# A change to a kernel

A Trainium2 kernel in Tile. Each change is traced through the code before it is run; then its result is given, and at the end why.

## The inputs

From the reference program:

~~~python
D_MODEL = 1024
BATCH = 1
SEQ = 512
DEPTH = 1
DEC_BATCH = 8
DEC_SEQ = 8
PAST_LEN = 4096
PAGE_SIZE = 128
N_MEM = 256
CONV_WIDTH = 3
D_CONV = D_MODEL
RWKV_HEAD = 64
RWKV_HEADS = D_MODEL // RWKV_HEAD
D_RWKV = RWKV_HEADS * RWKV_HEAD
DECAY_LORA = 64
ICL_LORA = 64
MEM_HEADS = 4
MEM_HEAD_DIM = D_MODEL // MEM_HEADS
D_MEM = MEM_HEADS * MEM_HEAD_DIM
N_BRANCH = 3
D_SHIFT = 3 * D_RWKV + DECAY_LORA + ICL_LORA
D_IN = 4 * D_CONV + D_SHIFT + D_RWKV + 2 * D_MEM + N_BRANCH * D_MODEL
NORM_EPS = 1e-6
GN_EPS = RWKV_HEAD * 1e-5
kernel_name = 'hybrid_shortconv_rwkv7_memxattn_step'
_first_inputs = setup_inputs
_narrow_inputs = setup_inputs
~~~

The reference program's inputs, by name, type and shape:

~~~text
x_prompt: float32 [1, 512, 1024]
x_sample: float32 [8, 8, 1024]
mem_prompt: float32 [1, 256, 1024]
cache_mem_k: float32 [1, 8, 256, 4, 256]
cache_mem_v: float32 [1, 8, 256, 4, 256]
state_conv: float32 [1, 8, 2, 1024]
state_shift: float32 [1, 8, 3200]
state_wkv: float32 [1, 8, 16, 64, 64]
norm_in: float32 [1, 1024]
w_in: float32 [1, 1024, 13440]
conv_w: float32 [1, 3, 1024]
conv_b: float32 [1, 1024]
shift_mu: float32 [1, 3200]
decay_w0: float32 [1, 1024]
decay_up: float32 [1, 64, 1024]
icl_a0: float32 [1, 1024]
icl_up: float32 [1, 64, 1024]
k_k: float32 [1, 1024]
k_a: float32 [1, 1024]
r_k: float32 [1, 16, 64]
ln_x_g: float32 [1, 1024]
ln_x_b: float32 [1, 1024]
norm_mem: float32 [1, 1024]
w_mem_kv: float32 [1, 1024, 2048]
w_branch: float32 [1, 3, 1024, 1024]
w_out: float32 [1, 1024, 1024]
norm_final: float32 [1024]
~~~

## The kernel

This version passes the check below. Parts that the changes do not touch are left out, as marked.

~~~python
from contextlib import ExitStack
import numpy as np
import concourse.bass as bass
import concourse.tile as tile
from concourse import mybir
from concourse._compat import with_exitstack
F32 = mybir.dt.float32
F32R = mybir.dt.float32r
AF = mybir.ActivationFunctionType
ALU = mybir.AluOpType
AX = mybir.AxisListType
PSUM = bass.MemoryType.PSUM
DRAM = bass.MemoryType.DRAM
TICK = [0]
KBUF = (7, 9)
KB = 2
WARM = 12
XS = (2, 3, 5, 6)
AH = 3
LK = 1
XL2 = 4
MLAG = 51
XLAG = 19
CB = 2
MANUAL = {mybir.EngineType.PE}
T = 576
HT = 288
CD = float(np.exp(-0.5))
PCOL = {}
# ... lines 30 to 35 left out
NPAR = _n
CCOL = {}
# ... lines 38 to 41 left out
NCONST = _n
WH, WB, WC, WG, WP, WGR, WQ, WGM, WM = 0, 8, 16, 24, 32, 57, 65, 73, (81, 89, 97)
def v3(t):
    return t.rearrange("p (h t) -> p h t", h=2)
def pr(t):
    return v3(t)[:, :, 0:256]
def sm(t):
    return v3(t)[:, :, 256:288]
def cs(c):
    return slice(c * 64, c * 64 + 64)
def c9(t):
    return t.rearrange("p (c t) -> p c t", t=64)
def f2(t, c):
    return t[:, c].rearrange("p n t -> p (n t)")
PARTS = ((slice(0, 256), 256), (slice(256, 576), 320))
@with_exitstack
def hybrid_step(ctx, tc, x_nat, x_t, mem_t, w_in, w_br, w_mk, w_mv, w_o, kc, vc, swkv,
# ... lines 59 to 61 left out
    V, S, G, TE, DMA = (nc.vector, nc.scalar, nc.gpsimd, nc.tensor, nc.sync)
    def tt(e, out, a, b, op):
        e.tensor_tensor(out=out, in0=a, in1=b, op=op)
    def stt(out, a, s, b, op0, op1):
        V.scalar_tensor_tensor(out=out, in0=a, scalar=s, in1=b, op0=op0, op1=op1)
    def act(out, in_, f=AF.Copy, **k):
        S.activation(out, in_, f, **k)
    ctx.enter_context(tc.manual_schedule(engines=MANUAL))
    cst = ctx.enter_context(tc.tile_pool(name="cst", bufs=1))
    wp = ctx.enter_context(tc.tile_pool(name="wp", bufs=2))
    keep = ctx.enter_context(tc.tile_pool(name="keep", bufs=1))
    drp = ctx.enter_context(tc.tile_pool(name="drp", bufs=2, space=DRAM))
    pm = ctx.enter_context(tc.tile_pool(name="pm", bufs=2, space=PSUM))
    psd = ctx.enter_context(tc.tile_pool(name="psd", bufs=2, space=PSUM))
    pch = ctx.enter_context(tc.tile_pool(name="pch", bufs=1, space=PSUM))
    NC1 = CCOL["init"][0]
    idt = cst.tile([128, 128], F32, name="idt")
    NX = NC1 - 128
    con = cst.tile([128, NX + 200 + 128 + T // 2], F32, name="con", tag="cx")
    par = cst.tile([128, NPAR], F32, name="par")
    DMA.dma_start(out=par, in_=par_d)
    def cc(n):
        a, b = CCOL[n]
        return con[:, a - 128:b - 128]
    def pc(n, j):
        a = PCOL[n][0] + j
        return par[:, a:a + 1]
    def pcs(n):
        a, b = PCOL[n]
        return par[:, a:b]
# ... lines 92 to 94 left out
    nhalf = cst.tile([128, 16], F32, name="nhalf")
# ... lines 96 to 100 left out
    omm = cst.tile([128, 25], F32, name="omm")
    V.tensor_scalar(omm, pcs("mu"), -1.0, 1.0, op0=ALU.mult, op1=ALU.add)
    w0h = cst.tile([128, 16], F32, name="w0h")
    a, b = PCOL["w0"][0], PCOL["a0"][1]
    V.tensor_scalar(w0h, par[:, a:b], 0.5, None, op0=ALU.mult)
    kah = cst.tile([128, 16], F32, name="kah")
    V.tensor_scalar(kah[:, 0:8], pcs("k_a"), 0.5, None, op0=ALU.mult)
    V.tensor_scalar(kah[:, 8:16], pcs("k_a"), -0.5, 1.0, op0=ALU.mult, op1=ALU.add)
    cvo = cst.tile([128, 8, 18], F32, name="cvo")
    sho = cst.tile([128, 25, 9], F32, name="sho")
    xh = keep.tile([128, 8, T], F32R, name="xh", tag="s1")
    xl = keep.tile([128, 8, T], F32R, name="xl", tag="s2")
    def inv_rms(tr, ntok, half, pool, ones, lags, out):
        nt = (ntok + 127) // 128
        sq = pool.tile([128, ntok], F32, name="sq")
        for k in range(8):
            t = pool.tile([128, ntok], F32, name="xn", bufs=2)
            act(sq if k == 0 else t, tr[k], AF.Square)
            if k:
                tt(V, sq, sq, t, ALU.add)
        yield lags[0]
        z = psd.tile([128, 512], F32, name="s")
        ss = pool.tile([128, nt], F32, name="ss")
        rs = pool.tile([128, nt], F32, name="rs%d" % nt)
        for i in range(nt):
            n = min(128, ntok - i * 128)
            TE.matmul(z[0:n, i:i + 1], sq[:, i * 128:i * 128 + n], ones[:, 0:1], start=True, stop=True)
        nf = ntok // 128
        for q in (slice(0, nf), slice(nf, nt))[:1 + (nt > nf)]:
            n = 128 if q.start == 0 else ntok - nf * 128
            V.tensor_scalar(ss[0:n, q], z[0:n, q], 1.0 / 1024, 1e-6, op0=ALU.mult, op1=ALU.add)
            tt(G, rs[0:n, q], ss[0:n, q], nhalf[0:n, q], ALU.pow)
        dgs = []
        for i in range(nt):
            n = min(128, ntok - i * 128)
            dg = pool.tile([128, 128], F32, name="dg%d" % i)
            V.tensor_scalar(dg[0:n], ident[0:n], rs[0:n, i:i + 1], None, op0=ALU.mult)
            dgs.append(dg)
        yield lags[1]
        bc = [pch.tile([128, 512], F32, name=n) for n in "co"[:ntok // half]]
        for i in range(nt):
            n = min(128, ntok - i * 128)
            t0 = i * 128
            while t0 < i * 128 + n:
                h = t0 // half
                t1 = min(i * 128 + n, (h + 1) * half)
                TE.matmul(bc[h][:, t0 - h * half:t1 - h * half], ones[0:n],
                          dgs[i][0:n, t0 - i * 128:t1 - i * 128], start=True, stop=True)
                t0 = t1
        out += [rs, bc]
    lw = [cst.tile([128, 1024], F32R, name="lw%d" % i) for i in range(2)]
    up, dn = slice(0, 64), slice(64, 128)
    def stacks(out, a, b):
        act(out[0][up], a[up])
        act(out[1][dn], a[dn])
        act(out[0][dn], b[dn])
        act(out[1][up], b[up])
    def lora_weights(pool):
        for i in range(2):
            cols = slice(512 * i, 512 * i + 512)
            a, b = (pool.tile([128, 512], F32, name="lt", bufs=4) for _ in range(2))
            DMA.dma_start(out=a, in_=lora_d[:, cols])
            DMA.dma_start(out=b[up], in_=lora_d[dn, cols])
            DMA.dma_start(out=b[dn], in_=lora_d[up, cols])
            stacks([w[:, cols] for w in lw], a, b)
            for o, q in ((0, dn), (1, up)):
                tt(V, lw[o][q, cols], b[q], lw[o][q, cols].bitcast(F32), ALU.subtract)
    lo_eng = [G]
    nload = [0]
    def wload(src, pool=wp, bufs=(3, 3)):
        out = []
        for i in range(2):
            w = pool.tile([128, 512], F32, name="w", bufs=bufs[0])
            DMA.dma_start(out=w, in_=src[:, i * 512:i * 512 + 512])
            h = pool.tile([128, 512], F32R, name="wh", bufs=bufs[1])
            l = pool.tile([128, 512], F32R, name="wl", bufs=bufs[1])
            act(h, w)
            tt(lo_eng[nload[0] % len(lo_eng)], l, w, h.bitcast(F32), ALU.subtract)
            nload[0] += 1
            out.append((h, l))
        return out
    def mm(src, rh=None, rl=None, n=HT, ps=None, parts=None):
        rh, rl = (xh, xl) if rh is None else (rh, rl)
        if parts is None:
            parts = wload(src.rearrange("p k f -> p (k f)"))
        nh = 1 if n == 256 else 2
        if ps is None:
            ps = pm.tile([128, 2, 512], F32, name="m")
        for k in range(8):
            h, l = parts[k // 4]
            f = slice(k % 4 * 128, k % 4 * 128 + 128)
            for i, (a, b) in enumerate(((h, rh), (h, rl), (l, rh))):
                for hf in range(nh):
                    TE.matmul(ps[:, hf, :n], a[:, f], b[:, k, hf * n:hf * n + n],
                              start=(k == 0 and i == 0), stop=(k == 7 and i == 2))
                if nh == 2 or i:
                    yield
        return ps
    def m3(ps):
        return ps[:, :, 0:HT]
    class Lane:
        def __init__(self):
            self.q, self.cur, self.wait = [], None, 0
        def busy(self):
            return self.cur is not None or bool(self.q)
        def step(self):
            if self.wait > 0:
                self.wait -= 1
                return
            if self.cur is None:
                if not self.q:
                    return
                self.cur = self.q.pop(0)
            try:
                self.wait = next(self.cur) or 0
            except StopIteration:
                self.cur, self.wait = None, 0
    chain_lane, post_lane, prep_lane, inv_lane, mrg_lane = (Lane() for _ in range(5))
    lanes = [chain_lane, post_lane, mrg_lane, inv_lane, prep_lane]
    def drive(main):
        for _ in main:
            TICK[0] += 1
            for ln in lanes:
                ln.step()
    SLOTS = ("s3", "s3c", "s3d", "s3b")
    with tc.tile_pool(name="xi", bufs=1) as xi:
        mtr = xi.tile([128, 8, 256], F32, name="mtr")
        trs = [keep.tile([128, 2, T], F32, name="tr", tag=t) for t in SLOTS]
        tr = [trs[k // 2][:, k % 2, :] for k in range(8)]
        ones = xi.tile([128, 128], F32, name="ones")
        V.memset(ones, 1.0)
        mh = xi.tile([128, 8, 256], F32R, name="mh")
        ml = xi.tile([128, 8, 256], F32R, name="ml")
        def mem():
            for k in range(8):
                g = pc("norm_mem", k)
                act(mh[:, k, :], mtr[:, k, :], scale=g)
                stt(ml[:, k, :], mtr[:, k, :], g, mh[:, k, :].bitcast(F32), ALU.mult, ALU.subtract)
        mrs, xrs = [], []
        kst = keep.tile([128, 8, 256], F32, name="kst", tag="s4")
        bcs = xi.tile([128, 256], F32, name="bcs")
        def mem_rms():
            yield from inv_rms([mtr[:, k, :] for k in range(8)], 256, 256, xi, ones, (MLAG, 8), mrs)
            act(bcs, mrs[1][0][:, 0:256])
        def norm_x():
            yield from inv_rms(tr, T, HT, xi, ones, (XLAG, XL2), xrs)
            for k in range(8):
                xn = xi.tile([128, T], F32, name="xn", bufs=2)
                for h in range(2):
                    stt(v3(xn)[:, h], v3(tr[k])[:, h], pc("norm_in", k), xrs[1][h][:, 0:HT], ALU.mult, ALU.mult)
                act(xh[:, k, :], xn)
                tt(V, xl[:, k, :], xn, xh[:, k, :].bitcast(F32), ALU.subtract)
        def kout(j, ps):
            while not mrs:
                yield 0
            tt(V, kst[:, j, :], ps[:, j % 2, 0:256], bcs, ALU.mult)
            if j % 4 == 3:
                S.dma_start(out=o_mk[j - 3:j + 1].rearrange("j p m -> p j m"), in_=kst[:, j - 3:j + 1, :])
        def ahead(n):
            if n < 8:
                nxt.append(wload(w_mk[n].rearrange("p k f -> p (k f)"), xi, KBUF))
            elif n < 16:
                nxt.append(wload(w_mv[n - 8], xi, KBUF))
        nxt = []
        def load_x(j):
            for i in range(4):
                if XS[i] == j:
                    DMA.dma_start(out=trs[i], in_=x_t[:, 2 * i:2 * i + 2])
                    if i == 3:
                        prep_lane.q.append(norm_x())
        def kv():
            z = psd.tile([128, 512], F32, name="s")
# ... lines 273 to 283 left out
            for j in range(8):
                if j % 2 == 0:
                    ps = pm.tile([128, 2, 512], F32, name="m")
# ... lines 287 to 290 left out
            pv = [pm.tile([128, 2, 512], F32, name="m") for _ in range(2)]
# ... lines 292 to 308 left out
            for t in range(2):
                st = xi.tile([128, 1024], F32, name="vst")
# ... lines 311 to 317 left out
    def slots(tag, n):
        t = keep.tile([128, n, T], F32, name="t" + tag, tag=tag)
        return [t[:, j, :] for j in range(n)]
    yc = sum((slots(t, 2) for t in SLOTS[:3]), [])
    orw = slots("s4", 7)
    el = ctx.enter_context(tc.tile_pool(name="el", bufs=1, reuse_waits="tile"))
    def etile(tag, dt=F32, **k):
        return el.tile([128, T], dt, name="e" + tag, tag=tag, **k)
    EARLY = [(i, j) for i in (2, 1) for j in range(8)]
    gates = {}
    QT = ("r", "k", "A", "B", "C", "D", "E1", "F")
    qt = []
    def queries():
        for j in range(8):
            ps = yield from mm(w_in[WQ + j])
            t = etile(QT[j])
            act(v3(t), m3(ps), scale=1.0 / 16)
            qt.append(t)
            yield "tile"
    with ExitStack() as rctx:
        shf = rctx.enter_context(tc.tile_pool(name="shf", bufs=1, reuse_waits="tile"))
        rw = rctx.enter_context(tc.tile_pool(name="rw", bufs=2, reuse_waits="tile"))
        cvp = rctx.enter_context(tc.tile_pool(name="cvp", bufs=1, reuse_waits="tile"))
        def shift(ps, idx, out, flat=True):
            E = shf.tile([128, 513 + 72], F32, name="E", tag="E")
# ... lines 343 to 365 left out
        def conv(j):
            U = cvp.tile([128, 514 + 80], F32, name="U")
# ... lines 368 to 371 left out
            c = cvp.tile([128, T], F32, name="c")
# ... lines 373 to 386 left out
            def up(i):
                return U[:, i:i + 512].rearrange("p (h t) -> p h t", h=2)
            def us(i, hf):
                return Us[:, 4 * hf:4 * hf + 4, i:i + 8]
            def ys(hf):
                return v3(y)[:, hf, 256:288].rearrange("p (b t) -> p b t", t=8)
            cb = pc("conv_b", j)
# ... lines 394 to 405 left out
            th = cvp.tile([128, T], F32, name="c")
# ... lines 407 to 410 left out
        def early_gates():
            for i, j in EARLY:
                ps = yield from mm(w_in[WM[i] + j])
                t = cvp.tile([128, T], F32, name="c")
                act(v3(t), m3(ps), AF.Tanh, scale=0.5)
                d = gates[i, j] = drp.tile([128, T], F32, name="gate%d%d" % (i, j), bufs=1)
                S.dma_start(out=d, in_=t)
                yield "tile"
        lxt = keep.tile([128, 2, T], F32R, name="lx", tag="s3b")
        lx = [lxt[:, i, :] for i in range(2)]
        xlo = [keep.tile([128, T], F32R, name="xlo", tag="s4b"),
               rw.tile([128, T], F32R, name="xlo1", bufs=1)]
        blkr = rw.tile([128, 128], F32R, name="blkr", bufs=1)
        def lora():
            act(blkr, cc("blk"))
            ps = yield from mm(w_in[WP + 24])
            lor, swp = etile("A"), etile("B")
            shift(ps, 24, lor)
            act(lor[up], lor[up], AF.Tanh)
            S.dma_start(out=swp[dn], in_=lor[up])
            S.dma_start(out=swp[up], in_=lor[dn])
            stacks(lx, lor, swp)
            for o, (a, b) in enumerate(((lor, swp), (swp, lor))):
                tt(V, xlo[o][up], a[up], lx[o][up].bitcast(F32), ALU.subtract)
                tt(V, xlo[o][dn], b[dn], lx[o][dn].bitcast(F32), ALU.subtract)
        sb = rw.tile([128, 2, 128], F32, name="sb", bufs=1)
        G.memset(sb, 0.0)
        zini = rw.tile([108, 352], F32, name="zini", bufs=1)
        S.dma_start(out=zini, in_=const_d[0:108, NC1:NC1 + 352])
        osb = []
        for i in range(2):
            t = rw.tile([128, 5, 2, 64], F32, name="osb%d" % i, bufs=1)
# ... lines 443 to 445 left out
        def stile():
            return psd.tile([128, 512], F32, name="s")
# ... lines 448 to 452 left out
        HOPU = 7
        HOP = 7
        READY = 92
        def proj(p, i):
            ps = yield from mm(w_in[WP + 8 * i + p])
            if i < 2:
                t = etile("rk"[i])
                shift(ps, 8 * i + p, t)
            else:
                t = fvas[p]
                shift(ps, 8 * i + p, t[:, :, 0, :], flat=False)
            got[p, i] = t
        got, fvas = {}, {}
        def prep(p):
            r, k = got[p, 0], got[p, 1]
            fs = slice(p * 128, p * 128 + 128)
            A = etile("A")
            B = etile("B")
            C = etile("C")
            D = etile("D")
            E1 = etile("E1")
            F = etile("F")
            R = etile("R")
# ... lines 476 to 499 left out
            rn = rw.tile([128, 9, 2], F32, name="rn", bufs=3)
# ... lines 501 to 509 left out
            fkb = rw.tile([128, 9, 2, 64], F32, name="fkb", bufs=2)
            fva = fvas[p] = rw.tile([128, 9, 3, 64], F32, name="fva", bufs=2)
# ... lines 512 to 516 left out
            pcl = rw.tile([128, 16], F32, name="pcl")
# ... lines 518 to 520 left out
            def ar(c):
                return fva[:, c, 1:3, :].rearrange("p n t -> p (n t)")
            msk = rw.tile([128, 2, 9, 128], F32, name="msk")
# ... lines 524 to 545 left out
            scr = drp.tile([36, 32, 32], F32, name="scr")
            sco = drp.tile([36, 33, 32], F32, name="sco")
# ... lines 548 to 554 left out
            nin = rw.tile([108, 32, 32], F32, name="nin", bufs=1)
# ... lines 556 to 562 left out
            eh, el_ = etile("R", F32R), etile("A", F32R)
# ... lines 564 to 579 left out
        def invert(p, msk, mu_, nin, sco, fkb, fva, pcl, rn):
            yield 28
            zp = pch.tile([128, 512], F32, name="c")
            Z = zp[0:108, 0:352].rearrange("p (m k) -> p m k", k=32)
            tmp = rw.tile([108, 11 * 32], F32, name="tmp", bufs=1)
# ... lines 585 to 602 left out
        def merge(p, msk, fkb, fva, pcl, rn, ready):
# ... lines 604 to 606 left out
            def move(g):
# ... lines 608 to 610 left out
                t = rw.tile([128, 4, 128], F32, name="chk%d" % g, bufs=1)
# ... lines 612 to 618 left out
                t = rw.tile([128, 4, 128], F32, name="vu%d" % g, bufs=1)
# ... lines 620 to 622 left out
            def chunk_rows(out, z, cl):
                act(out[0:64], z[0:64])
                n = cl.stop - cl.start
                tt(V, out[64:128].rearrange("p c (h t) -> p c h t", h=2),
                   z[64:128].rearrange("p c (h t) -> p c h t", h=2),
                   rn[64:128, cl, :].unsqueeze(3).to_broadcast([64, n, 2, 64]), ALU.mult)
            def wy(cl):
# ... lines 630 to 632 left out
                def heads(z, h):
                    return z[hr[h], 0:64 * n].rearrange("p (c t) -> p c t", c=n)
# ... lines 635 to 639 left out
                yt = el.tile([128, n, 128], F32, name="yt", tag="v", bufs=2)
# ... lines 641 to 658 left out
            rws = rw.tile([128, 2, 64], F32, name="rws", bufs=1)
# ... lines 660 to 664 left out
            t1 = el.tile([128, 16, 32], F32, name="t1", tag="v", bufs=2)
# ... lines 666 to 668 left out
            z = stile()
            def group(u):
                q, n = 32 * (u % 4), 32 * (u // 4)
                return z[q:q + 32, n:n + 32]
# ... lines 673 to 698 left out
            t = rw.tile([128, 2, 128], F32, name="chs", bufs=1)
# ... lines 700 to 709 left out
        def chain(p, msk, fva, chk, vu, ys, rws, pcl):
            zsb = rw.tile([128, 2, 64], F32, name="zsb", bufs=1)
            def sample_s0():
                z = stile()
                z3 = z[:, 0:128].rearrange("p (n t) -> p n t", n=2)
                for b in range(8):
                    for h in range(2):
                        rows = slice(64 * h, 64 * h + 64)
                        TE.matmul(z3[rows, :, 8 * b:8 * b + 8], S0[rows, cs(b)], rws[rows, :, 8 * b:8 * b + 8],
                                  start=True, stop=True)
                act(zsb, z3)
            ob = osb[p % 2]
            for c in range(9):
                while ys[c] is None:
                    yield 0
                if c == 4:
                    while snew[0] < p:
                        yield 0
                    S0 = rw.tile([128, 512], F32, name="S0", bufs=1)
# ... lines 729 to 736 left out
                if c == g0:
                    po = pch.tile([128, 512], F32, name="o")
# ... lines 739 to 754 left out
                if c < 8:
                    ps = po[:, 256 + (c - g0) * 128:384 + (c - g0) * 128]
                    TE.matmul(ps, chk[c], vu[c], start=(c == 0), stop=(c % 2 == 1), skip_group_check=True)
                    for h in range(2):
# ... lines 759 to 761 left out
                        if c:
                            stt(d, b, pcl[rows, c:c + 1], d, ALU.mult, ALU.add)
                        else:
                            V.tensor_scalar(d, b, pcl[rows, c:c + 1], None, op0=ALU.mult)
                if last:
                    for q in range(n):
# ... lines 768 to 770 left out
            for h in range(2):
                rows = slice(64 * h, 64 * h + 64)
                S.dma_start(out=o_wp[p, rows, :], in_=sb[rows, 0, h * 64:h * 64 + 64])
            done[0] = p + 1
            post_lane.q.append(post(p, S0, vu[8], chk[8], pcl))
        def post(p, S0, vu8, chk8, pcl):
            ms = [rw.tile([128, 8, 64], F32, name="mb", tag="mb", bufs=1),
                  el.tile([128, 8, 64], F32, name="mb1", tag="v", bufs=2)]
# ... lines 779 to 782 left out
            for h in range(2):
                TE.matmul(z[64 * h:64 * h + 64], chk8[:, h * 64:h * 64 + 64], ms[h].rearrange("p b v -> p (b v)"),
                          start=True, stop=True)
            tt(V, S0, z, S0, ALU.add)
            snew[0] = p + 1
            tt(G, S0.rearrange("p (b v) -> p b v", b=8), S0.rearrange("p (b v) -> p b v", b=8),
# ... lines 789 to 792 left out
            st = rw.tile([128, 3, 10], F32, name="st", bufs=1)
            V.tensor_reduce(st[:, 0, :], of, axis=AX.X, op=ALU.add)
            V.tensor_scalar(st[:, 0, :], st[:, 0, :], 1.0 / 64, None, op0=ALU.mult)
            tt(G, of, of, st[:, 0, :].unsqueeze(2).to_broadcast([128, 10, 64]), ALU.subtract)
            yield 1
            sq = rw.tile([128, 10, 64], F32, name="sq", tag="mb", bufs=1)
            act(sq, of, AF.Square)
            V.tensor_reduce(st[:, 1, :], sq, axis=AX.X, op=ALU.add)
            G.tensor_scalar(st[:, 1, :], st[:, 1, :], 1.0 / 64, 64e-5, op0=ALU.mult, op1=ALU.add)
            tt(G, st[:, 2, :], st[:, 1, :], nhalf[:, 0:10], ALU.pow)
            yield 12
# ... lines 804 to 809 left out
            gn = shf.tile([128, T], F32, name="gn", tag="E")
            act(pr(gn), z.rearrange("p (h t) -> p h t", h=2), AF.Identity, scale=pc("ln_g", p), bias=pc("ln_b", p))
            z = stile()
            TE.transpose(z[:, 0:128], sq2[:, 4, :], ident)
            act(sm(gn), z[:, 0:64].rearrange("p (h t) -> p h t", h=2), AF.Identity, scale=pc("ln_g", p), bias=pc("ln_b", p))
            tt(G, orw[p], orw[p], gn, ALU.add)
        def rwkv_main():
            yield from lora()
            n = [0, 0]
            def filler():
                es = early_gates()
                def one():
                    for x in es:
                        yield x
                        if x == "tile":
                            return
                    yield
                    yield "tile"
                for j in range(8):
                    while j >= 6 and want[0] < 8:
                        yield from one()
                    yield from conv(j)
# ... lines 832 to 834 left out
            cg = filler()
            more = True
            while True:
                p = n[0] // 2
                if n[1] in fvas:
                    yield from proj(n[1], 2)
                    n[1] += 1
                elif p < 8 and want[0] >= p:
                    yield from proj(p, n[0] % 2)
                    n[0] += 1
                    if n[0] % 2 == 0:
                        prep_lane.q.append(prep(p))
                elif more:
                    more = False
                    for x in cg:
                        if x == "tile":
                            more = True
                            break
                        yield
                elif any(ln.busy() for ln in lanes) or n[1] < 8:
                    yield
                else:
                    return
        drive(rwkv_main())
    S.dma_start(out=o_conv, in_=cvo)
    S.dma_start(out=o_shift, in_=sho)
    late = ctx.enter_context(tc.tile_pool(name="late", bufs=1, reuse_waits="tile"))
    acc = late.tile([128, 8, T], F32, name="acc")
    def split(ys):
        yh = late.tile([128, 8, T], F32R, name="yh", tag="yh")
        yl = late.tile([128, 8, T], F32R, name="yl", tag="yl")
        for k in range(8):
            act(yh[:, k, :], ys[k])
            tt(V, yl[:, k, :], ys[k], yh[:, k, :].bitcast(F32), ALU.subtract)
        return yh, yl
    def branch(i, yh, yl, first=False, merged=None):
        for j in range(8):
            if (i, j) in gates:
                th = etile("v", bufs=2)
                DMA.dma_start(out=th, in_=gates[i, j])
            else:
                ps = yield from mm(w_in[WM[i] + j])
                th = etile("v", bufs=2)
                act(v3(th), m3(ps), AF.Tanh, scale=0.5)
            ps = yield from mm(w_br[8 * i + j], yh, yl)
            if first:
                stt(v3(acc[:, j, :]), v3(th), 1.0, m3(ps), ALU.add, ALU.mult)
                continue
            stt(v3(th), v3(th), 1.0, m3(ps), ALU.add, ALU.mult)
            if merged is None:
                tt(G, acc[:, j, :], acc[:, j, :], th, ALU.add)
            else:
                mgh, mgl = merged
                tt(G, th, acc[:, j, :], th, ALU.add)
                act(mgh[j], th, scale=0.5)
                stt(mgl[:, j, :], th, 0.5, mgh[j].bitcast(F32), ALU.mult, ALU.subtract)
    parts = split(yc)
    kvt = []
    def load_kv(h, tag):
        t = keep.tile([128, 2, 2, 256], F32, name="kv", tag=tag)
        DMA.dma_start(out=t[:, 0], in_=o_mk[2 * h:2 * h + 2].rearrange("j p m -> p j m"))
        DMA.dma_start(out=t[:, 1], in_=o_mv[:, h * 256:h * 256 + 256].rearrange("(i p) f -> p i f", p=128))
        kvt.append(t)
    for h in range(3):
        load_kv(h, SLOTS[h])
    kvl = keep.tile([128, 2, 2, 256], F32R, name="kvl", tag=SLOTS[3])
    def stile():
        return psd.tile([128, 512], F32, name="s")
    with ExitStack() as actx:
        wk = actx.enter_context(tc.tile_pool(name="wk", bufs=2, reuse_waits="tile"))
        def softmax(z):
            mx = wk.tile([128, 2, 2], F32, name="mx")
            zz = z.rearrange("p (i m) -> p i m", i=2)
            V.tensor_reduce(mx[:, 0, :], zz, axis=AX.X, op=ALU.max, negate=True)
            pe = el.tile([128, 2, 256], F32, name="pe", tag="R")
            for i in range(2):
                act(pe[:, i, :], zz[:, i, :], AF.Exp, bias=mx[:, 0, i:i + 1], accum_out=mx[:, 1, i:i + 1])
            rc = wk.tile([128, 2], F32, name="rc")
            V.reciprocal(rc, mx[:, 1, :])
            tt(G, pe, pe, rc.unsqueeze(2).to_broadcast([128, 2, 256]), ALU.mult)
            return pe
        turn = [0]
        def halves(hi, lo, x):
            act(hi, x)
            tt(V, lo, x, hi.bitcast(F32), ALU.subtract)
        ql = cst.tile([128, 2, 512], F32R, name="ql", tag="cx")
        qh = lw[0].rearrange("p (d t) -> p d t", d=2)
        kh = lw[1][:, 0:512].rearrange("p (d m) -> p d m", d=2)
        vh = lw[1][:, 512:1024].rearrange("p (m f) -> p m f", m=2)
        def split_qk(h):
            for d in range(2):
                halves(qh[:, d].rearrange("p (h t) -> p h t", h=2), ql[:, d].rearrange("p (h t) -> p h t", h=2),
                       pr(qt[2 * h + d]))
            halves(kh, kvl[:, 0], kvt[h][:, 0])
        def three(out, terms):
            n = 3 * len(terms)
            for i, (a, b) in enumerate((x, y) for (xh_, xl_), (yh_, yl_) in terms
                                       for x, y in ((xh_, yh_), (xh_, yl_), (xl_, yh_))):
                TE.matmul(out, a, b, start=(i == 0), stop=(i == n - 1))
        def attend_prompt():
# ... lines 935 to 937 left out
            for h in range(4):
                vl = kvl[:, 1]
                halves(vh, vl, kvt[h][:, 1])
                if h == 1:
                    load_kv(3, SLOTS[0])
                ph = wk.tile([128, 2, 4, 128], F32R, name="ph", bufs=1)
                pl = wk.tile([128, 2, 4, 128], F32R, name="pl", bufs=1)
                for g in range(2):
# ... lines 946 to 962 left out
                    z = z.rearrange("p (m i t) -> p m i t", m=2, i=2)
                    gs = slice(2 * g, 2 * g + 2)
                    act(ph[:, :, gs, :], z)
                    tt(V, pl[:, :, gs, :], z, ph[:, :, gs, :].bitcast(F32), ALU.subtract)
                    yield 7
                if h < 3:
                    split_qk(h + 1)
                for d in range(2):
                    z = stile()
                    fs = slice(d * 128, d * 128 + 128)
                    three(z, [((vh[:, mt, fs], vl[:, mt, fs]),
                               (ph[:, mt].rearrange("p i t -> p (i t)"), pl[:, mt].rearrange("p i t -> p (i t)")))
                              for mt in range(2)])
                    act(pr(qt[2 * h + d]), z.rearrange("p (h t) -> p h t", h=2))
                    yield 7
        qb = wk.tile([128, 8, 8, 32], F32, name="qb", bufs=1)
        V.memset(qb, 0.0)
        for j in range(8):
            h = j // 2
            for s in range(2):
                V.tensor_copy(qb[:, j, 4 * s:4 * s + 4, h * 8:h * 8 + 8],
                              sm(qt[j])[:, s].rearrange("p (b t) -> p b t", t=8))
        def attend_sample():
            def cache(src):
                t = wk.tile([128, 1024], F32, name="kb", bufs=KB)
                DMA.dma_start(out=t, in_=src)
                return t
            nxt = [cache(kc[0, 0]), cache(kc[0, 1])]
            yield 41
            zs = pch.tile([128, 512], F32, name="c")
            for n in range(16):
                g, j = n // 8, n % 8
                if n < 14:
                    nxt.append(cache(kc[(n + 2) // 8, (n + 2) % 8]))
                kb = nxt.pop(0).rearrange("p (b m) -> p b m", b=4)
                for b in range(4):
                    TE.matmul(zs[32 * b:32 * b + 32, g * 256:g * 256 + 256], qb[:, j, 4 * g + b, :],
                              kb[:, b, :], start=(j == 0), stop=(j == 7))
                yield 9
            nxt = [cache(vc[0, 0:128]), cache(vc[0, 128:256])]
            while turn[0]:
                yield 0
# ... lines 1005 to 1022 left out
            zo = pch.tile([128, 512], F32, name="o")
            for n in range(16):
                b, mt = n // 2, n % 2
                g, bb = b // 4, b % 4
                if n < 14:
                    nxt.append(cache(vc[(n + 2) // 2, (n + 2) % 2 * 128:(n + 2) % 2 * 128 + 128]))
                vb = nxt.pop(0)
                for h in range(4):
                    TE.matmul(zo[32 * h:32 * h + 32, g * 256:g * 256 + 256], pz[:, mt, b, h, :],
                              vb[:, h * 256:h * 256 + 256], start=(bb == 0 and mt == 0),
                              stop=(bb == 3 and mt == 1))
                yield 6
            while turn[0]:
                yield 0
            turn[0] = 1
            so = el.tile([128, 2, 2, 128], F32, name="so", tag="R")
# ... lines 1039 to 1045 left out
            for j in range(8):
                act(sm(qt[j]), z[:, j % 2 * 256:j % 2 * 256 + 256].rearrange("p (g h t) -> p g h t", g=2, h=4)[:, :, j // 2, :])
        chain_lane.q.append(attend_prompt())
        post_lane.q.append(attend_sample())
        def first():
            yield from branch(0, *parts, first=True)
            while chain_lane.busy() or post_lane.busy():
                yield
        drive(first())
    def gate(w, ys):
        for j in range(8):
            ps = yield from mm(w_in[w + j])
            th = etile("v", bufs=2)
            act(v3(th), m3(ps), AF.Tanh, scale=0.5)
            stt(v3(th), v3(th), 1.0, m3(ps), ALU.add, ALU.mult)
            stt(ys[j], th, 0.5, ys[j], ALU.mult, ALU.mult)
    drive(gate(WGM, qt))
    drive(branch(2, *split(qt)))
    ow = orw
    drive(gate(WGR, ow))
    fin = ctx.enter_context(tc.tile_pool(name="fin", bufs=1, reuse_waits="tile"))
    mgl = fin.tile([128, 8, T], F32R, name="mgl")
    mgh = [etile(t, F32R) for t in QT]
    parts = split(ow)
    wo = []
    def wout(n, lag):
        def place(pool, *parts):
            r = []
            for tag, m in parts:
                t = pool.tile([128, m, 512], F32R, name="wo" + tag, tag=tag)
                r += [t[:, i, :] for i in range(m)]
            return r
        if n == 0:
            h, l = place(keep, *((t, 2) for t in SLOTS)), place(keep, ("s4", 7), ("s4b", 1))
        else:
            h, l = place(late, ("yh", 8)), place(late, ("yl", 8))
        wo.append((h, l))
        for k in range(8):
            w = wp.tile([128, 512], F32, name="w", bufs=3)
            DMA.dma_start(out=w, in_=w_o[k, :, n * 512:n * 512 + 512])
            act(h[k], w)
            tt(G if k % 2 else V, l[k], w, h[k].bitcast(F32), ALU.subtract)
            yield lag
    nt = 16 - sum((1, j) in gates for j in range(8))
    prep_lane.q.append(wout(0, min(27, (24 * nt - 16) // 8 - 1)))
    drive(branch(1, *parts, merged=(mgh, mgl)))
    for _ in wout(1, 0):
        pass
    res = keep.tile([128, 4, 1024], F32, name="res", tag="s1")
    DMA.dma_start(out=res, in_=x_nat[0:512, :].rearrange("(i p) f -> p i f", p=128))
    re2 = keep.tile([128, 4, 1024], F32, name="re2", tag="s2")
    DMA.dma_start(out=re2[0:64, 0, :], in_=x_nat[512:576, :])
    nfb = re2[:, 3, :]
    DMA.dma_start(out=nfb, in_=nfin.partition_broadcast(128))
    fs_ = fin.tile([128, 5, 5], F32, name="fs_")
    for hf in range(2):
        h, l = wo[hf]
        for i in range(5):
            n = 128 if i < 4 else 64
            last = hf == 1 and i == 4
            f = fs_[0:n, i]
            y = (res[:, i, :] if i < 4 else re2[0:n, 0, :])
            ot = re2[0:n, 1 + i % 2, :]
            for q, (c0, c1) in enumerate(((0, 256), (256, 512)) if last else ((0, 512),)):
                ps = pm.tile([128, 2, 512], F32, name="m")
                for k in range(8):
                    for m, (a, b) in enumerate(((mgh[k], h), (mgh[k], l), (mgl[:, k, :], h))):
                        TE.matmul(ps[0:n, 0, 0:c1 - c0], a[:, i * 128:i * 128 + n], b[k][:, c0:c1],
                                  start=(k == 0 and m == 0), stop=(k == 7 and m == 2))
                hs = slice(hf * 512 + c0, hf * 512 + c1)
                tt(V, y[:, hs], ps[0:n, 0, 0:c1 - c0], y[:, hs], ALU.add)
                act(ot[:, hs], y[:, hs], AF.Square, scale=1.0 / 32, accum_out=f[:, hf + q:hf + q + 1])
                if hf:
                    tt(V, y[:, hs], y[:, hs], nfb[0:n, hs], ALU.mult)
                else:
                    V.tensor_scalar(f[:, 0:1], f[:, 0:1], 1e-6, None, op0=ALU.add)
                    tt(G, y[:, hs], y[:, hs], nfb[0:n, hs], ALU.mult)
            if hf:
                if last:
                    tt(G, f[:, 0:1], f[:, 0:1], f[:, 1:2], ALU.add)
                tt(G, f[:, 3:4], f[:, 0:1], f[:, hf + q:hf + q + 1], ALU.add)
                tt(G, f[:, 4:5], f[:, 3:4], nhalf[0:n, 0:1], ALU.pow)
                act(ot[:, 0:512], y[:, 0:512], scale=f[:, 4:5])
                DMA.dma_start(out=o_y[i * 128:i * 128 + n, 0:512], in_=ot[:, 0:512])
                V.tensor_scalar(ot[:, 512:1024], y[:, 512:1024], f[:, 4:5], None, op0=ALU.mult)
                S.dma_start(out=o_y[i * 128:i * 128 + n, 512:1024], in_=ot[:, 512:1024])
def _consts():
    c = np.zeros((128, NCONST), np.float32)
    def put(n, a):
        lo, hi = CCOL[n]
        c[:a.shape[0], lo:hi] = a.reshape(a.shape[0], -1)
    put("ident", np.eye(128, dtype=np.float32))
    s, t = np.meshgrid(np.arange(64), np.arange(64), indexing="ij")
    for n, same in (("mgp", np.ones((64, 64), bool)), ("mgs", (s // 8) == (t // 8))):
        m = np.concatenate([(s < t) & same, (s <= t) & same], axis=1)
        put(n, np.concatenate([m, m], axis=0).astype(np.float32))
    i = np.arange(128)
    put("blk", (i[:, None] // 64 == i[None, :] // 64).astype(np.float32))
    put("sel", ((i[:, None] % 64) // 8 == np.arange(8)[None, :]).astype(np.float32))
    z = np.zeros((3, 36, 11, 32), np.float32)
    for q in range(3):
# ... lines 1147 to 1151 left out
def _tok(xp_, xs_):
    p = xp_.reshape(2, 256, -1)
    s = xs_.reshape(2, 32, -1)
    return np.concatenate([p, s], axis=1).reshape(T, -1)
def _feat(a, k):
    a = a.reshape(a.shape[:-1] + (k, 128))
    return np.moveaxis(np.moveaxis(a, -1, 0), -1, 1)
def kernel(**inputs):
    import concourse.bacc as bacc
    from concourse.bass_utils import run_bass_kernel_spmd
    I = {k: np.asarray(v) for k, v in inputs.items()}
    xt = _tok(I["x_prompt"], I["x_sample"])
    mem = I["mem_prompt"][0]
    def tiles(w):
        n = w.shape[1] // 128
        return w.reshape(8, 128, n, 128).transpose(2, 1, 0, 3)
# ... lines 1168 to 1177 left out
    arrays = {
        "x_nat": xt, "x_t": xt.T.reshape(8, 128, T).transpose(1, 0, 2),
        "mem_t": mem.T.reshape(8, 128, 256).transpose(1, 0, 2),
        "w_in": tiles(I["w_in"][0]),
        "w_br": np.concatenate([tiles(I["w_branch"][0, i]) for i in range(3)], axis=0),
        "w_mk": tiles(wkv[:, :1024]), "w_mv": wkv[:, 1024:].reshape(8, 128, 1024),
        "w_o": I["w_out"][0].reshape(8, 128, 1024),
# ... lines 1185 to 1188 left out
    outs = {"o_y": (T, 1024), "o_mk": (8, 128, 256), "o_mv": (256, 1024), "o_conv": (128, 8, 18),
            "o_shift": (128, 25, 9), "o_wp": (8, 128, 64), "o_ws": (8, 128, 512)}
    nc = bacc.Bacc("TRN2", target_bir_lowering=False, num_devices=1)
    args = []
    for n in arrays:
        arrays[n] = np.ascontiguousarray(arrays[n])
        args.append(nc.dram_tensor(n + "_in", arrays[n].shape, mybir.dt.from_np(arrays[n].dtype), kind="ExternalInput").ap())
    for n, s in outs.items():
        args.append(nc.dram_tensor(n, s, F32, kind="ExternalOutput").ap())
# ... lines 1198 to 1200 left out
    R = {n: np.asarray(r[n]).reshape(s) for n, s in outs.items()}
    y = R["o_y"].reshape(2, HT, 1024)
    yp = y[:, :256].reshape(1, 512, 1024)
    ys = y[:, 256:].reshape(8, 8, 1024)
    mk = R["o_mk"].reshape(1024, 256).T.reshape(1, 1, 256, 4, 256)
    mv = R["o_mv"].reshape(1, 1, 256, 4, 256)
# ... lines 1207 to 1217 left out
~~~

## The check

Each version is built for the chip and then run in the instruction-level simulator with its race detector on. The run must end, and the outputs must be finite and agree with the reference within bounds. A version can fail by a data race, a semaphore race, a deadlock, NaN or inf, wrong values, a read of memory that it has not written, or a refusal by the build. The simulator fills memory that was never written with NaN and refuses most reads of bytes that still belong to an earlier tile. Tile gives a tile its slot at its first write; tiles of one tag take their slots in the order in which the code first writes them, while other ready work may be reordered; a deadlock over slots is found when the kernel is built.

## Change 1, to the kernel above

~~~diff
--- before.py
+++ after.py
@@ -148,7 +148,7 @@
                           dgs[i][0:n, t0 - i * 128:t1 - i * 128], start=True, stop=True)
                 t0 = t1
         out += [rs, bc]
-    lw = [cst.tile([128, 1024], F32R, name="lw%d" % i) for i in range(2)]
+    lw = [cst.tile([128, 1024], F32R, name="lw%d" % i, tag="lw%d" % i) for i in range(2)]
     up, dn = slice(0, 64), slice(64, 128)
     def stacks(out, a, b):
         act(out[0][up], a[up])
@@ -859,7 +859,7 @@
     S.dma_start(out=o_conv, in_=cvo)
     S.dma_start(out=o_shift, in_=sho)
     late = ctx.enter_context(tc.tile_pool(name="late", bufs=1, reuse_waits="tile"))
-    acc = late.tile([128, 8, T], F32, name="acc")
+    acc = [late.tile([128, T], F32, name="acc", tag="acc%d" % j) for j in range(8)]
     def split(ys):
         yh = late.tile([128, 8, T], F32R, name="yh", tag="yh")
         yl = late.tile([128, 8, T], F32R, name="yl", tag="yl")
@@ -878,14 +878,14 @@
                 act(v3(th), m3(ps), AF.Tanh, scale=0.5)
             ps = yield from mm(w_br[8 * i + j], yh, yl)
             if first:
-                stt(v3(acc[:, j, :]), v3(th), 1.0, m3(ps), ALU.add, ALU.mult)
+                stt(v3(acc[j]), v3(th), 1.0, m3(ps), ALU.add, ALU.mult)
                 continue
             stt(v3(th), v3(th), 1.0, m3(ps), ALU.add, ALU.mult)
             if merged is None:
-                tt(G, acc[:, j, :], acc[:, j, :], th, ALU.add)
+                tt(G, acc[j], acc[j], th, ALU.add)
             else:
                 mgh, mgl = merged
-                tt(G, th, acc[:, j, :], th, ALU.add)
+                tt(G, th, acc[j], th, ALU.add)
                 act(mgh[j], th, scale=0.5)
                 stt(mgl[:, j, :], th, 0.5, mgh[j].bitcast(F32), ALU.mult, ALU.subtract)
     parts = split(yc)
@@ -1052,21 +1052,158 @@
             while chain_lane.busy() or post_lane.busy():
                 yield
         drive(first())
-    def gate(w, ys):
-        for j in range(8):
+    def gate(w, ys, P):
+        for j in PAIRS:
             ps = yield from mm(w_in[w + j])
             th = etile("v", bufs=2)
             act(v3(th), m3(ps), AF.Tanh, scale=0.5)
             stt(v3(th), v3(th), 1.0, m3(ps), ALU.add, ALU.mult)
             stt(ys[j], th, 0.5, ys[j], ALU.mult, ALU.mult)
-    drive(gate(WGM, qt))
-    drive(branch(2, *split(qt)))
+            if j > 3:
+                P.pair(ys, j - 4)
+    sp = ctx.enter_context(tc.tile_pool(name="sp", bufs=1, reuse_waits="tile"))
+    fs_ = sp.tile([128, 5, 5], F32, name="fs_")
+    H0, H1 = slice(0, HT), slice(HT, T)
+    class Parts:
+        def __init__(self):
+            self.h = late.tile([128, 8, T], F32R, name="yh", tag="yh")
+            self.l = late.tile([128, 8, T], F32R, name="yl", tag="yl")
+            self.t42 = []
+            for i in range(2):
+                a, b = (keep.tile([128, 2, T], F32R, name="t42", tag=t) for t in SLOTS[2 * i:2 * i + 2])
+                self.t42.append((a, b))
+            self.t3 = [sp.tile([128, 4, HT], F32R, name="t3" + n) for n in "hl"]
+        def pair(self, ys, k):
+            a, b = ys[k], ys[k + 4]
+            def two(x, h, l):
+                act(h, x)
+                tt(V, l, x, h.bitcast(F32), ALU.subtract)
+            t3 = sp.tile([128, HT], F32, name="t3")
+            tt(V, t3, b[:, H1], a[:, H1], ALU.subtract)
+            tt(V, a[:, H1], a[:, H1], a[:, H0], ALU.subtract)
+            two(a, self.h[:, k, :], self.l[:, k, :])
+            two(b, self.h[:, k + 4, :], self.l[:, k + 4, :])
+            tt(V, b[:, H1], b[:, H1], a[:, H1], ALU.subtract)
+            tt(V, b[:, H0], b[:, H0], b[:, H1], ALU.subtract)
+            two(t3, self.t3[0][:, k, :], self.t3[1][:, k, :])
+            h, l = self.t42[k // 2]
+            two(b, h[:, k % 2, :], l[:, k % 2, :])
+        def op(self, n, k, lo):
+            y = self.l if lo else self.h
+            if n == "B11":
+                return y[:, k, H0]
+            if n == "T1":
+                return y[:, k, H1]
+            if n == "B21":
+                return y[:, k + 4, H0]
+            if n == "B22":
+                return y[:, k + 4, H1]
+            if n == "T3":
+                return self.t3[lo][:, k, :]
+            return self.t42[k // 2][lo][:, k % 2, H0 if n == "T4" else H1]
+    def raw(src, half):
+        t = sp.tile([128, 512], F32, name="a", bufs=7)
+        DMA.dma_start(out=t, in_=src.rearrange("p k f -> p (k f)")[:, half * 512:half * 512 + 512])
+        return t
+    def area():
+        return sp.tile([128, 512], F32, name="a", bufs=7)
+    def load_group(s0, s1):
+        yield raw(s0, 0), area()
+        yield raw(s0, 1)
+        yield raw(s1, 0)
+        yield raw(s1, 1)
+    def group(raws, P, following):
+        (a11, s1w), a12, a21, a22 = raws
+        nxt = []
+        def more():
+            if following is not None:
+                nxt.append(next(following))
+        more()
+        def hl(w):
+            h = wp.tile([128, 512], F32R, name="wh", bufs=3)
+            l = wp.tile([128, 512], F32R, name="wl", bufs=3)
+            act(h, w)
+            tt(V, l, w, h.bitcast(F32), ALU.subtract)
+            return h, l
+        X = pm.tile([128, 2, 512], F32, name="m")
+        Y = pm.tile([128, 2, 512], F32, name="m")
+        a, b, e, c = (z[:, i, 0:HT] for z in (X, Y) for i in range(2))
+        def prod(bank, w, n, start, stop):
+            for k in range(4):
+                f = slice(k * 128, k * 128 + 128)
+                for i, (wi, lo) in enumerate(((0, 0), (0, 1), (1, 0))):
+                    TE.matmul(bank, w[wi][:, f], P.op(n, k, lo), start=(start and k == 0 and i == 0),
+                              stop=(stop and k == 3 and i == 2), skip_group_check=True)
+                    if (k * 3 + i) % 2:
+                        yield
+        r0 = etile("R")
+        r1 = cst.tile([128, T], F32, name="r1", tag="cx")
+        w = hl(a11)
+        tt(V, s1w, a21, a22, ALU.add)
+        yield from prod(a, w, "B11", True, False)
+        act(r0[:, H0], a)
+        w = hl(s1w)
+        tt(V, a21, a11, a21, ALU.subtract)
+        tt(V, s1w, s1w, a11, ALU.subtract)
+        more()
+        yield from prod(e, w, "T1", True, False)
+        act(r1[:, H1], e)
+        w = hl(a12)
+        tt(V, a12, a12, s1w, ALU.subtract)
+        yield from prod(b, w, "B21", True, True)
+        w = hl(s1w)
+        more()
+        yield from prod(a, w, "T2", False, False)
+        act(r0[:, H1], a)
+        w = hl(a12)
+        more()
+        yield from prod(e, w, "B22", False, True)
+        yield from prod(a, hl(a21), "T3", False, True)
+        act(r1[:, H0], a)
+        tt(V, r0[:, H0], b, r0[:, H0], ALU.add)
+        tt(V, r1[:, H1], r1[:, H0], r1[:, H1], ALU.add)
+        yield from prod(c, hl(a22), "T4", True, True)
+        tt(V, r0[:, H1], e, r0[:, H1], ALU.add)
+        tt(V, r1[:, H0], c, r1[:, H0], ALU.add)
+        return r0, r1, nxt
+    def branch_w(i, P, mgh=None):
+        raws = list(load_group(w_br[8 * i], w_br[8 * i + 1]))
+        for g in range(4):
+            ths = []
+            for j in (2 * g, 2 * g + 1):
+                th = etile("v", bufs=2)
+                DMA.dma_start(out=th, in_=gates[i, j])
+                ths.append(th)
+            j = 8 * i + 2 * g + 2
+            r0, r1, raws = yield from group(raws, P, load_group(w_br[j], w_br[j + 1]) if g < 3 else None)
+            for j, th, r in zip((2 * g, 2 * g + 1), ths, (r0, r1)):
+                stt(th, th, 1.0, r, ALU.add, ALU.mult)
+                ac = acc[j]
+                if mgh is None:
+                    tt(G, ac, ac, th, ALU.add)
+                else:
+                    tt(G, th, ac, th, ALU.add)
+                    act(mgh[j], th, scale=0.5)
+                    mgl.append(late.tile([128, T], F32R, name="mgl", tag="acc%d" % j))
+                    stt(mgl[j], th, 0.5, mgh[j].bitcast(F32), ALU.mult, ALU.subtract)
+    def other_gates():
+        for i, j in EARLY:
+            if (i, j) not in gates:
+                ps = yield from mm(w_in[WM[i] + j])
+                t = etile("v", bufs=2)
+                act(v3(t), m3(ps), AF.Tanh, scale=0.5)
+                gates[i, j] = drp.tile([128, T], F32, name="gate%d%d" % (i, j), bufs=1)
+                S.dma_start(out=gates[i, j], in_=t)
+    PAIRS = (0, 4, 1, 5, 2, 6, 3, 7)
+    drive(other_gates())
+    P = Parts()
+    drive(gate(WGM, qt, P))
+    drive(branch_w(2, P))
     ow = orw
-    drive(gate(WGR, ow))
-    fin = ctx.enter_context(tc.tile_pool(name="fin", bufs=1, reuse_waits="tile"))
-    mgl = fin.tile([128, 8, T], F32R, name="mgl")
+    P = Parts()
+    drive(gate(WGR, ow, P))
+    mgl = []
     mgh = [etile(t, F32R) for t in QT]
-    parts = split(ow)
     wo = []
     def wout(n, lag):
         def place(pool, *parts):
@@ -1076,7 +1213,7 @@
                 r += [t[:, i, :] for i in range(m)]
             return r
         if n == 0:
-            h, l = place(keep, *((t, 2) for t in SLOTS)), place(keep, ("s4", 7), ("s4b", 1))
+            h, l = place(keep, ("s1", 8)), place(keep, ("s2", 8))
         else:
             h, l = place(late, ("yh", 8)), place(late, ("yl", 8))
         wo.append((h, l))
@@ -1086,30 +1223,31 @@
             act(h[k], w)
             tt(G if k % 2 else V, l[k], w, h[k].bitcast(F32), ALU.subtract)
             yield lag
-    nt = 16 - sum((1, j) in gates for j in range(8))
-    prep_lane.q.append(wout(0, min(27, (24 * nt - 16) // 8 - 1)))
-    drive(branch(1, *parts, merged=(mgh, mgl)))
+    prep_lane.q.append(wout(0, (168 - 16) // 8 - 1))
+    drive(branch_w(1, P, mgh))
     for _ in wout(1, 0):
         pass
-    res = keep.tile([128, 4, 1024], F32, name="res", tag="s1")
-    DMA.dma_start(out=res, in_=x_nat[0:512, :].rearrange("(i p) f -> p i f", p=128))
-    re2 = keep.tile([128, 4, 1024], F32, name="re2", tag="s2")
-    DMA.dma_start(out=re2[0:64, 0, :], in_=x_nat[512:576, :])
-    nfb = re2[:, 3, :]
+    res = keep.tile([128, 3, 1024], F32, name="res", tag="s4")
+    DMA.dma_start(out=res, in_=x_nat[0:384, :].rearrange("(i p) f -> p i f", p=128))
+    rs3 = keep.tile([128, 1024], F32, name="rs3", tag=SLOTS[2])
+    DMA.dma_start(out=rs3, in_=x_nat[384:512, :])
+    rs4 = cst.tile([128, 1024], F32, name="rs4", tag="lw0")
+    DMA.dma_start(out=rs4[0:64], in_=x_nat[512:576, :])
+    nfb = cst.tile([128, 1024], F32, name="nfb", tag="lw1")
     DMA.dma_start(out=nfb, in_=nfin.partition_broadcast(128))
-    fs_ = fin.tile([128, 5, 5], F32, name="fs_")
+    ots = [keep.tile([128, 1024], F32, name="ot", tag=t) for t in SLOTS[0:2]]
     for hf in range(2):
         h, l = wo[hf]
         for i in range(5):
             n = 128 if i < 4 else 64
             last = hf == 1 and i == 4
             f = fs_[0:n, i]
-            y = (res[:, i, :] if i < 4 else re2[0:n, 0, :])
-            ot = re2[0:n, 1 + i % 2, :]
+            y = (res[:, i, :] if i < 3 else rs3 if i < 4 else rs4[0:n])
+            ot = ots[i % 2][0:n]
             for q, (c0, c1) in enumerate(((0, 256), (256, 512)) if last else ((0, 512),)):
                 ps = pm.tile([128, 2, 512], F32, name="m")
                 for k in range(8):
-                    for m, (a, b) in enumerate(((mgh[k], h), (mgh[k], l), (mgl[:, k, :], h))):
+                    for m, (a, b) in enumerate(((mgh[k], h), (mgh[k], l), (mgl[k], h))):
                         TE.matmul(ps[0:n, 0, 0:c1 - c0], a[:, i * 128:i * 128 + n], b[k][:, c0:c1],
                                   start=(k == 0 and m == 0), stop=(k == 7 and m == 2))
                 hs = slice(hf * 512 + c0, hf * 512 + c1)
~~~

### Trace

1. The hunks in order.
 - `lw`: explicit tags `lw0`, `lw1`, same shape.
 - `acc`: one [128, 8, T] tile becomes eight [128, T] tiles, tags `acc0`..`acc7` in `late`; `branch` indexes `acc[j]`.
 - `gate` takes `P`, walks `PAIRS` and calls `P.pair`. New pool `sp` holds `fs_`, `t3`, `t3h`, `t3l` and seven `a` slots. `Parts` takes `yh`, `yl` and the four SLOTS tags.
 - `group` and `branch_w`: seven half-size products into two `pm` tiles, results in el tag `R` and cst tag `cx`. `other_gates` fills the remaining gate tiles. `mgl` becomes eight tiles on tags `acc%d`.
 - `wout(0)` moves to `s1`/`s2` with lag 18. `res` goes to `s4`, `rs3` to `s3d`, `rs4`/`nfb` to `lw0`/`lw1`, `ots` to `s3`/`s3c`.

2. `pair` algebra. Write a=(B11,B12), b=(B21,B22). `t3` = B22-B12. Then a[H1] = B12-B11 = T1, and the split stores B11|T1 in row k. Splitting b stores B21|B22 in row k+4. Next b[H1] = B22-T1 = T2, and b[H0] = B21-T2, the negative of the textbook T4. `t42` gets that in H0 and T2 in H1. `op` returns H0 for "T4" and H1 for "T2". Every raw value is read before it is overwritten: `t3` comes first, and B22 is split before b[H1] changes.

3. `group` algebra. `raw(s0,0)` is columns 0:512, so k 0..3 of output tile 2g (A11); A12, A21 and A22 follow. `s1w`=A21+A22 (S1); `a21`=A11-A21 (S3); `s1w`=S1-A11 (S2); `a12`=A12-S2 (S4). The old contents of s1w and a12 are split by `hl` before each is overwritten: `w = hl(s1w)` precedes S2, `w = hl(a12)` precedes S4.
 - Bank a: P1=A11·B11, copied to r0[H0]; + S2·T2 gives U2, copied to r0[H1]; + S3·T3 gives U3, copied to r1[H0].
 - Bank e: P5=S1·T1, copied to r1[H1]; + S4·B22.
 - Bank b: A12·B21. Bank c: A22·(-T4).
 - r0[H0]=P1+P2 is C11. r0[H1]=P5+P3+U2 is C12. r1[H1]=U3+P5 is C22. r1[H0]=U3-P4 is C21.
 Is r1[H0] changed before r1[H1] needs U3? `tt(V, r1[:, H1], r1[:, H0], r1[:, H1], ALU.add)` stands before the add of c. All four signs hold, including the flipped T4.

4. PSUM. X and Y are [128, 2, 512] fp32, so a, b, e, c are four separate banks. Only k==0, i==0 with `start` True clears bits, in its own bank. Does the ACT copy in the middle disturb the accumulation? The Trainium skill's PSUM page says ScalarE and VectorE accesses do not change the written bits, and that a synchronised read of a partial sum is allowed. Tile orders PE's next write of bank a after `act(r0[:, H0], a)`. `skip_group_check=True` is passed, as in `chain`. At the end V reads b, then e, while PE writes c; the banks differ. The next group's X reuses a slot whose readers come earlier in code.

5. Tag `a`, 7 slots, by first write. Start: a11, a12, a21, a22 (4). Group 0: first `more()` writes a11' (5). `area()` writes nothing, so s1w is first written by the V add (6). Second `more()`: a12' (7). Third: a21' needs a slot; a11's last reader is `tt(V, s1w, s1w, a11, ALU.subtract)`, already issued. Fourth: a22' needs one; s1w's last reader is its second `hl`, before the third `more()`. Group 1 starts with four filled and three free once S4, S3 and a22 have been split: same pattern. In group 3 `following` is None, so nothing is loaded. Every wait points to earlier code, so no cycle arises. The tuple shape also matches: four `more()` calls give [(a11', area'), a12', a21', a22'].

6. Tags `wh`/`wl`, 3 slots, seven splits per group. The fourth split (S2) waits for the first product, issued three products earlier. The seventh waits for the fourth. PE is in program order and each product's operands are issued before it, so this closes too.

7. Tag `v`, 2 slots: both gate loads live in one group, and their last accesses (`stt` and the G add, or the `mgl` write for branch 1) precede the next group's loads. `other_gates` fills every (2,j) and (1,j) not yet in `gates`, so `gates[i, j]` is always a written DRAM tile. Flat `stt(th, th, 1.0, r, ...)` matches `v3`, since H0/H1 are the two 288-token halves.

8. Gate order 0,4,1,5,2,6,3,7: `pair(ys, j - 4)` runs after ys[j-4] and ys[j] are both scaled. The second `Parts` rewrites `yh`, `yl`, `t42` and `t3h`/`t3l` in `gate(WGR)`, after all matmuls of `branch_w(2)` in PE order. PE does not need those new writes until `branch_w(1)`. Is `t42` laid over live data? The kv tiles and `kvl` were last read in attention, which `first()` drains.

9. `mgl[j]` takes slot `acc%d` of the same j. `tt(G, th, ac, th, ALU.add)` is the last read of acc[j] and is upstream of the write through th. Appends run j=0..7, matching the index. `mgh` reuses the query tags after `pair` has consumed qt. `r1` on `cx` follows `ql`, dead after attention; 2304 bytes fit in ql's 4096.

10. `wout(0)` on `s1`/`s2`: xh and xl are last read by `gate(WGR)`, issued before. Ticks: six yields per product, 42 per group, 168 in all; eight steps at 19 ticks end at tick 153, so `wo[0]` is complete before `wout(1)`. A late completion would not be hidden, but the count fits. `wout(1)` overwrites `yh`/`yl` after the last product.

11. Final tiles: `res` needs 12288 bytes against 7·2304=16128 in `s4`. `rs3` and `ots` need 4096 against 4608. `rs4` and `nfb` equal `lw`'s 4096. Only rs4[0:64] is loaded and only rs4[0:n], n=64, is read. Rows 0:384, 384:512 and 512:576 cover x_nat. `fs_` columns are written by `accum_out` before reads, as indices are unchanged. orw's last readers are in `pair`, before `res`.

12. Space. `sp`: 7·2048 + 2·4608 + 1152 + 100 = 24804 bytes; `late` is unchanged. `fin` (18432 + 100) is gone. `wk`, closed before `sp` opens, printed at least qb 8192 + ph, pl 8192 + kb 8192 = 24576 plus small tiles. The new pool stands in space of about that size or more; a total cannot be formed from the printed lines.

13. Operands: each new V op reads at most one PSUM input; GpSimd touches only SBUF. All inputs start at partition 0. Matmul operands are F32R tiles written as F32R, N=288. Accuracy: operands are sums of two to four terms, each split hi/lo with only the lo·lo term dropped, so error grows by a small factor over the old scheme.

14. Weighing. No fault was found. The riskiest new access is PE adding S2·T2 into bank a after ACT has read the unfinished sum; Tile's ordering on the bank and the untouched written bits close it. What remains open is the space total and the unseen tolerance. The forecast is a pass.

Verdict before the run: it passes the check (chance of passing: 84 in 100).

### Result

The version passed the check. It also gave the right result on a Trainium2 chip.

## Why change 1 passed

A near version deadlocked:

~~~text
DeadlockException: Deadlock detected!
Tile rs3_14245 (needed by I-14246, InstDMACopy from kernel.py::1230) is waiting for a slot of tag 's3d' of pool 'keep' (bufs=1); all of that tag's slots are held by t42_12507.
Tile wos1_13115 (needed by I-13119, InstActivation from kernel.py::68) is waiting for a slot of tag 's1' of pool 'keep' (bufs=1); all of that tag's slots are held by xh_95.
Tile w_13385 (needed by I-13386, InstDMACopy from kernel.py::174) is waiting for a slot of tag 'w' (without tag= or offset=, a tile's tag is its name) of pool 'wp' (bufs=3); all of that tag's slots are held by w_13117, w_13222, w_13365.
[cut]
~~~

From that version to this one (the hunks that bear on the fault; 6 others are left out):

~~~diff
--- before.py
+++ after.py
@@ -1173,11 +1172,6 @@
             ths = []
             for j in (2 * g, 2 * g + 1):
-                if (i, j) in gates:
-                    th = etile("v", bufs=2)
-                    DMA.dma_start(out=th, in_=gates[i, j])
-                else:
-                    ps = yield from mm(w_in[WM[i] + j])
-                    th = etile("v", bufs=2)
-                    act(v3(th), m3(ps), AF.Tanh, scale=0.5)
+                th = etile("v", bufs=2)
+                DMA.dma_start(out=th, in_=gates[i, j])
                 ths.append(th)
             j = 8 * i + 2 * g + 2
@@ -1191,6 +1185,16 @@
                     tt(G, th, ac, th, ALU.add)
                     act(mgh[j], th, scale=0.5)
-                    stt(mgl[:, j, :], th, 0.5, mgh[j].bitcast(F32), ALU.mult, ALU.subtract)
+                    mgl.append(late.tile([128, T], F32R, name="mgl", tag="acc%d" % j))
+                    stt(mgl[j], th, 0.5, mgh[j].bitcast(F32), ALU.mult, ALU.subtract)
+    def other_gates():
+        for i, j in EARLY:
+            if (i, j) not in gates:
+                ps = yield from mm(w_in[WM[i] + j])
+                t = etile("v", bufs=2)
+                act(v3(t), m3(ps), AF.Tanh, scale=0.5)
+                gates[i, j] = drp.tile([128, T], F32, name="gate%d%d" % (i, j), bufs=1)
+                S.dma_start(out=gates[i, j], in_=t)
     PAIRS = (0, 4, 1, 5, 2, 6, 3, 7)
+    drive(other_gates())
     P = Parts()
     drive(gate(WGM, qt, P))
~~~

The place most easily broken is `wout(0)`, which now writes its weights into tags `s1` and `s2`, still owned by `xh` and `xl`. Every `mm(w_in[...])` reads those two tiles.

In the near version `branch_w` ran `ps = yield from mm(w_in[WM[i] + j])` for each gate missing from `gates`, while `prep_lane` was already running `wout(0)`. The message names both edges. `wos1_13115` waits for `s1`, held by `xh_95`, at an activation. `w_13385` waits for one of three `w` slots in `wp`, at a DMA of line 174, which lies in `wload`, so it is a gate weight load. `w_13117` is likely the first `wout` tile, unreleasable until `act(h[k], w)` gets its `s1` slot; the makers of the other two holders are not named. The missing gate matmul needs `w` and keeps `xh` alive, so the circle closes. `rs3_14245`, waiting on `s3d`, is likely a follower.

Here `drive(other_gates())` fills every gate before `Parts()`, and `branch_w` only loads `gates[i, j]`. The last reader of `xh` is then `gate(WGR, ow, P)`, ahead of `wout(0)`. The rule comes from the code and the message: a slot with `bufs=1` passes on only after its old tile's last reader. The passing version also ran correctly on the chip.

The trace in hindsight. Step 10 decided it: "xh and xl are last read by `gate(WGR)`, issued before", supported by step 7's finding that `other_gates` fills the rest. It did not follow the shared `w` slots of `wp`, the other half of the circle. Recounted: 6 yields times 7 products is 42, times 4 groups 168; lag 18; 24804 bytes for `sp`.

Step 13 is false in "operands are sums of two to four terms": `a11`, `a12`, `a22`, B11, B21 and B22 enter unsummed, and the two-to-four count fits only S1 to S4 and T1 to T4.

Step 12 rested on left-out lines for the space total, and step 13 guessed the tolerance. The result settles both.

To carry over. When a prefetch is moved onto the slot of a long-lived tile, list every later reader of that tile, conditional ones included, and check whether such a reader needs a staging slot that the prefetch itself holds.
